# A change to a kernel

A Trainium2 kernel in raw Bass. Each change is traced through the code before it is run; then its result is given, and at the end why.

## The inputs

From the reference program:

~~~python
D_MODEL = 1024
BATCH = 1
SEQ = 512
DEPTH = 1
HEAD_DIM = 64
A_HEADS = 8
A_KV_HEADS = 2
A_WINDOW = 128
B_HEADS = 8
B_KV_GROUPS = 2
CMP_BLOCK = 32
CMP_STRIDE = 16
CMP_HIDDEN = 256
SLC_BLOCK = 64
SLC_TOPK = 16
NSA_WINDOW = 512
NUM_BUCKETS = 32
MAX_DISTANCE = 128
D_FF = 2816
CONV_WIDTH = 3
Q_BLOCK = 128
EPS = 1e-6
NEG = -1e30
BIG = 1e30
A_Q_DIM = A_HEADS * HEAD_DIM
A_KV_DIM = A_KV_HEADS * HEAD_DIM
B_Q_DIM = B_HEADS * HEAD_DIM
B_KV_DIM = B_KV_GROUPS * HEAD_DIM
B_GATE_DIM = 3 * B_HEADS
IN_SPLITS = (A_Q_DIM, A_KV_DIM, A_KV_DIM, B_Q_DIM, B_KV_DIM, B_KV_DIM, B_KV_DIM, B_KV_DIM, B_KV_DIM, B_KV_DIM, B_GATE_DIM, D_MODEL, D_MODEL)
IN_DIM = sum(IN_SPLITS)
IN_OFFSETS = tuple(int(o) for o in np.cumsum(IN_SPLITS)[:-1])
MEM_TOKENS = 256
ROPE_THETA = 10000.0
RMS_EPS = 1e-6
NEG_INF = -1e30
MLA_HEADS = 8
Q_LORA = 256
KV_LORA = 128
MLA_NOPE = 64
MLA_ROPE = 32
MLA_QK = MLA_NOPE + MLA_ROPE
MLA_V = 64
MLA_W = MLA_HEADS * MLA_V
DIFF_HEADS = 4
DIFF_D = 32
def setup_inputs(seed=0):
    out = dict(first_inputs(seed))
    for name, value in second_inputs(seed + 1).items():
        if name != "x":
            out[name + "_2"] = value
    return out
def setup_inputs(seed=0):
    import zlib
    import numpy as np
    out = dict(_drawn_inputs(seed))
    spreads = {}
    factors = {'norm_mix': 8.0,
     'attn_sinks': 8.0,
     'cmp_pos_k': 8.0,
     'norm_ffn': 3.42,
     'conv_b': 6.588,
     'norm_g_2': 8.0,
     'mla_q_norm_g_2': 8.0,
     'mla_kv_norm_g_2': 8.0,
     'mla_qn_g_2': 8.0,
     'mla_kn_g_2': 8.0,
     'diff_qn_g_2': 8.0,
     'diff_kn_g_2': 8.0,
     'diff_lambda_2': 3.683,
     'diff_subln_g_2': 8.0,
     'mem_norm_g_2': 8.0,
     'mem_qn_g_2': 8.0,
     'mem_kn_g_2': 8.0}
    for name, (base, spread) in spreads.items():
        noise = np.random.default_rng([zlib.crc32(name.encode()), seed]).standard_normal(out[name].shape)
        drawn = base * np.exp(spread * noise) if base else spread * noise
        out[name] = __import__('jax').numpy.asarray(drawn.astype(out[name].dtype))
    for name, factor in factors.items():
        out[name] = (out[name] * factor).astype(out[name].dtype)
    return out
~~~

## The kernel

This version passes the check below. Parts that the changes do not touch are left out, as marked.

~~~python
import math
import numpy as np
import concourse.bass as bass
from concourse import mybir
F = mybir.dt.float32
R = mybir.dt.float32r
I32 = mybir.dt.int32
ALU = mybir.AluOpType
ACT = mybir.ActivationFunctionType
AX = mybir.AxisListType
P = 128
SEQ = 512
# ... lines 13 to 15 left out
DH = 64
# ... lines 17 to 32 left out
GC = AHEAD + [u for i in range(-1, 7) for u in fills(i)]
# ... lines 34 to 51 left out
COL = {}
# ... lines 53 to 65 left out
class Chain:
    def __init__(self, eng, sem):
        self.eng, self.sem, self.n = eng, sem, 0
    def link(self, ins):
        self.n += 1
        ins.then_inc(self.sem, 1)
        self.eng.wait_ge(self.sem, self.n)
def build(nc, t, out):
    from contextlib import ExitStack
    ctx = ExitStack()
    with ctx:
        def sb(name, shape, dt=F):
            return ctx.enter_context(nc.sbuf_tensor(name, shape, dt))
        def sem(name):
            return ctx.enter_context(nc.semaphore(name))
        X = sb("X", [P, KT, SEQ])
        FX = sb("FX", [P, 8, SEQ])
# ... lines 83 to 94 left out
        CL = sb("CL", [P, NCOL])
# ... lines 96 to 107 left out
        PS = ctx.enter_context(nc.psum_tensor("PS", [P, 8, SEQ], F))
        tb_dram = nc.dram_tensor("bias_rows", [16, OH], F, kind="Internal").ap()
        bias_a = nc.dram_tensor("bias_a", [NH, P, 256], F, kind="Internal").ap()
        bias_b = nc.dram_tensor("bias_b", [NH, P, SEQ], F, kind="Internal").ap()
        bias_c = nc.dram_tensor("bias_c", [NH, P, CMP_W], F, kind="Internal").ap()
# ... lines 113 to 115 left out
        RT = sb("RT", [P, 10])
# ... lines 117 to 119 left out
        def hi(tile):
            return BHI[:, tile, :] if tile < 24 else HHI[:, tile - 24, :]
        def lo(tile):
            return BLO[:, tile, :] if tile < 24 else HLO[:, tile - 24, :]
        def part(w, tile):
            return (hi, lo)[w](tile)
# ... lines 126 to 133 left out
        ld_x = [sem(f"ld_x{j}") for j in range(4)]
        ld_cols, ld_small, ld_mem, ld_bias = sem("ld_cols"), sem("ld_small"), sem("ld_mem"), [sem("ld_bias0"), sem("ld_bias1")]
        ld_oh, ld_tbl, ld_cmp, st_rows, ld_w2 = sem("ld_oh"), sem("ld_tbl"), sem("ld_cmp"), sem("st_rows"), sem("ld_w2")
        raw_loaded = [sem("raw_loaded0"), sem("raw_loaded1")]
        split_hi, split_lo, unit_used = sem("split_hi"), sem("split_lo"), sem("unit_used")
        consts, dve_step, act_step = sem("consts"), sem("dve_step"), sem("act_step")
        n_sq, n_acc, n_tot, n_rin, n_rstd, n_hi, n_lo, scaled = [sem("norm_" + s) for s in
            ("sq", "acc", "tot", "rin", "rstd", "hi", "lo", "scaled")]
        SCALED = dict(proj=0, merge=11, ffn=19, z=19 + 2 * NF)
        ga_done, ga_sig, ua_half, ua_done, ld_xr = [sem(s) for s in ("ga_done", "ga_sig", "ua_half", "ua_done", "ld_xr")]
        spread, mem_sq = sem("spread"), sem("mem_sq")
        mem_hi, mem_lo = sem("mem_hi"), sem("mem_lo")
        mla_sq = sem("mla_sq")
        oh_mm, oh_ev, tbl_ready = sem("oh_mm"), sem("oh_ev"), sem("tbl_ready")
# ... lines 148 to 153 stand in the diff
            ("gelu_done", "gelu_t", "gelu_copied", "cmp_mm", "cmp_hi", "cmp_lo")]
        merge_act, merge_dve = sem("merge_act"), sem("merge_dve")
        x1_done, x2_done = sem("x1_done"), sem("x2_done")
        ffn_act, ffn_dve = sem("ffn_act"), sem("ffn_dve")
        h_tok, h_sq, h_v, h_rin, h_rs, h_nrm, h_tr, h_hi, h_lo = [sem("head_" + s) for s in
            ("tok", "sq", "v", "rin", "rs", "nrm", "tr", "hi", "lo")]
        z_done, lam_sum, lam_exp, vm_hi, vm_lo = [sem(s) for s in ("z_done", "lam_sum", "lam_exp", "vm_hi", "vm_lo")]
        y_out, stored = sem("y_out"), sem("stored")
        diag = sem("diag")
        ATT = {g: {s: sem(f"{g}_{s}") for s in
                   ("scores", "biased", "exped", "normed", "turned", "p_hi", "p_lo", "pv", "y_f", "y_hi", "y_lo")}
               for g in ("ab", "dm", "mla")}
        dm_sq, dm_tot, dm_rin, dm_rstd, dm_y, dm_hi, dm_lo, k_mm = [sem(s) for s in
            ("dm_sq", "dm_tot", "dm_rin", "dm_rstd", "dm_y", "dm_hi", "dm_lo", "k_mm")]
        DM_ORDER = [("mem", 0), ("diff", 0), ("diff", 1), ("mem", 1), ("diff", 2), ("diff", 3), ("mem", 2), ("mem", 3)]
        CAUSAL = dict(spans=[(0, 128), (0, 256), (0, 384), (0, 512)], place=[(0, 0), (2, 0), (0, 128), (1, 0)],
                      groups=[[1], [0, 2], [3]])
        WITH_CMP = dict(spans=CAUSAL["spans"] + [(0, 32)] * 4,
                        place=CAUSAL["place"] + [(2, 256 + 32 * q_) for q_ in range(4)], groups=[[1, 4, 5, 6, 7], [0, 2], [3]])
        WINDOW = dict(spans=[(0, 128), (0, 256), (128, 256), (256, 256)],
                      place=[(0, 0), (0, 128), (1, 0), (1, 256)], groups=[[0, 1], [2, 3]])
        MEMORY = dict(spans=[(0, 256)] * 4, place=[(0, 0), (0, 256), (1, 0), (1, 256)], groups=[[0, 1], [2, 3]])
# ... lines 176 to 181 stand in the diff
                return GROUP[name][1][m["n"] % 2]
            return PT_AB[m["i"] % 2] if m["i"] else 18
        def causal_kb(kb):
            return kb * P, SEQ
        def window_kb(kb):
            return kb * P, min(SEQ, kb * P + 2 * P)
        def vtok(w, b):
            v = cat(w, V_AT, 3).rearrange("p (t n) -> p t n", t=NT)
            return lambda kb: v[:, kb, b * P:(b + 1) * P]
        ab = []
# ... lines 192 to 209 stand in the diff
        for h in range(4):
            for m in range(2):
                f = 64 * (h % 2) + 32 * m
                rows = slice(f, f + 32)
                dv = [cat(w, DV, 2).rearrange("p (t n) -> p t n", t=NT) for w in (0, 1)]
                dm.append(dict(kind="bias", h=h, q=[part(w, DQ + h // 2)[rows] for w in (0, 1)],
                               k=[part(w, DK + h // 2)[rows] for w in (0, 1)],
                               v=[(lambda kb, w=w, h=h, dv=dv: dv[w][:, kb, (h // 2) * P:(h // 2 + 1) * P]) for w in (0, 1)],
                               nkb=4, kb=causal_kb, b0=[384 - 128 * q_ for q_ in range(4)], scale=32 ** -0.5,
                               y=h, rows=slice(64 * (h % 2), 64 * (h % 2) + 64), ytile=Y_DM + h // 2, ztile=4 + h // 2,
                               bank=6 + h % 2, first=m == 1, last=m == 1, mode=("hold", "sub")[m], diff=True, **CAUSAL))
        for h in range(4):
            rows = slice(64 * (h % 2), 64 * (h % 2) + 64)
            mk = [cat(w, MK, 1).rearrange("p (t n) -> p t n", t=2) for w in (0, 1)]
            mv = [cat(w, MV, 1).rearrange("p (t n) -> p t n", t=2) for w in (0, 1)]
            dm.append(dict(kind="bias", b0=[0, 0, 0, 0], h=h, q=[part(w, MQ + h // 2)[rows] for w in (0, 1)],
                           k=[mk[w][rows, h // 2, :] for w in (0, 1)],
                           v=[(lambda kb, w=w, h=h, mv=mv: mv[w][:, kb, (h // 2) * P:(h // 2 + 1) * P]) for w in (0, 1)],
                           nkb=2, kb=lambda kb: (0, SEQ), scale=64 ** -0.5, y=4 + h, rows=rows,
                           ytile=Y_DM + 2 + h // 2, ztile=6 + h // 2, bank=6 + h % 2, first=True, last=True, **MEMORY))
        dm = [m for n, h in DM_ORDER for m in (dm[2 * h:2 * h + 2] if n == "diff" else dm[8 + h:9 + h])]
        for n, m in enumerate([m for m in dm if m["last"]]):
            m["y"], m["bank"] = n, 6 + n % 2
        mla = []
        for h in range(NH):
            lv = [cat(w, LV, 4).rearrange("p (t n) -> p t n", t=NT) for w in (0, 1)]
            mla.append(dict(kind="bias", q=[part(w, LQ + h)[0:96] for w in (0, 1)],
                            k=[part(w, LK[h])[0:96] for w in (0, 1)],
                            v=[(lambda kb, w=w, h=h, lv=lv: lv[w][:, kb, (h // 2) * P:(h // 2 + 1) * P]) for w in (0, 1)],
                            nkb=4, kb=causal_kb, b0=[384 - 128 * q_ for q_ in range(4)], scale=96 ** -0.5,
                            y=h, rows=slice(64 * (h % 2), 64 * (h % 2) + 64), ytile=LQ + h // 2, ztile=h // 2,
                            bank=6 + h % 2, first=True, last=True, **CAUSAL))
        for maps in (ab, dm, mla):
            n = ng = nt = 0
            s_bank, t_bank = {}, {}
            for i, m in enumerate(maps):
                m["g0"], m["t0"] = ng, nt
                m["s_free"], m["t_free"] = [], []
                for g, qs in enumerate(m["groups"]):
                    b = m["place"][qs[0]][0]
                    m["s_free"].append(s_bank.get(b))
# ... lines 251 to 364 left out
        def _(sp):
            sp.dma_start(RAW[:, 0, :], t["wstream"][0]).then_inc(raw_loaded[0], 16)
            sp.dma_start(TBL[0:NBUCKET, :], t["table"]).then_inc(ld_tbl, 16)
            sp.dma_start(FX[0:NBUCKET + 1, :, :].rearrange("p a b -> p (a b)")[:, 0:OH], t["onehot"]).then_inc(ld_oh, 16)
            sp.dma_start(RAW[:, 1, :], t["wstream"][1]).then_inc(raw_loaded[1], 16)
            sp.dma_start(RW[:, :], bass.AP(t["rows"].tensor, 0, [[0, P], [1, NROW]])).then_inc(ld_small, 16)
            sp.dma_start(POS[:, :], t["pos"]).then_inc(ld_small, 16)
            w = t["wstream"]
            for c in range(2, UNIT["wout"] + 1):
# ... lines 374 to 378 left out
                elif c < UNIT["ua"]:
                    kind, n = GC[c - UNIT["gc"]]
# ... lines 381 to 409 left out
        def _(pool):
# ... lines 411 to 425 left out
            with pool.Fori(1, NU // 2) as i:
                for s in range(2):
                    pool.wait_ge(split_hi, 2 * i + (s + 1))
                    pool.tensor_tensor(WLO[:, s, :], RAW[:, s, :], WHI[:, s, :].bitcast(F), ALU.subtract).then_inc(split_lo, 1)
        @block.scalar
        def _(act):
            chain = Chain(act, act_step)
            def stream(c, n=0, i=0):
# ... lines 434 to 438 left out
                act.activation(WHI[:, c % 2, :], RAW[:, c % 2, :], ACT.Copy).then_inc(split_hi, 1)
            def used(c, n=0, i=0):
                act.wait_ge(unit_used, (c + 1) + n * i)
            def norm_tile(k, i, s, done=None):
# ... lines 443 to 449 left out
                act.activation(tile_at(HHI, i, s), x, ACT.Copy, scale=gain_at(NORM_GAIN[k], i, s)).then_inc(n_hi, 1)
                for m in range(per):
                    act.activation(SQ[(n + m) % 2], x, ACT.Square, scale=gain_at("g_final", i, s) if m else 1.0).then_inc(n_sq, 1)
# ... lines 453 to 462 left out
            for kt in range(KT):
                if kt % 2 == 0:
                    act.wait_ge(ld_x[kt // 2], 16)
                act.activation(HHI[:, kt, :], X[:, kt, :], ACT.Copy, scale=col("g_mix", kt)).then_inc(n_hi, 1)
            stream(1)
            for kt in range(KT):
                if kt == 2:
                    stream(2)
                    act.wait_ge(oh_mm, 1)
                    for b in range(5):
                        a, e = OH * b // 5, OH * (b + 1) // 5
                        ins = act.activation(FX[0:16, :, :].rearrange("p a b -> p (a b)")[:, a:e], PS[0:16, 2 + b, 0:e - a], ACT.Copy)
# ... lines 475 to 479 left out
            act.dma_start(tb_dram, FX[0:16, :, :].rearrange("p a b -> p (a b)")[:, 0:OH]).then_inc(st_rows, 16)
# ... lines 481 to 483 left out
            def bias_spread(h0, off, n, heads=NH):
                return bass.AP(tb_dram.tensor, h0 * OH + off + P - 1, [[OH, heads], [-1, P], [1, n]])
            u = UNIT["proj"]
            for c in range(13):
                if c >= 2:
# ... lines 489 to 495 stand in the diff
                if c in (5, 7):
                    half = (c - 5) // 2 * 4
                    act.dma_start(bias_b[half:half + 4], bias_spread(8 + half, OH_A, SEQ, 4)).then_inc(spread, 16)
                if c in (9, 10):
                    for pg in range(4 * (c - 9), 4 * (c - 9) + 4):
# ... lines 501 to 503 left out
            def bias_load(y):
                h = (y % 8 // 2) + 4 * (y % 2)
                n, src = (256, bias_a) if y < 8 else (SEQ, bias_b)
                act.dma_start(FX[:, 2 + y % 2, 0:n], src[h]).then_inc(ld_bias[y % 2], 16)
            u = UNIT["vtok"]
            act.wait_ge(n_rstd, 1)
            def blocks_high(w):
                act.wait_ge(cb_built, w + 1)
                act.activation(cat(0, CB[w], 4), PB[:, 0:2048], ACT.Copy).then_inc(cb_hi, 1)
# ... lines 513 to 517 left out
            for tk in range(NT):
                act.activation(vh[:, tk, :], PS[:, 4 + tk, 0:384], ACT.Copy, scale=RT[:, tk:tk + 1]).then_inc(v_hi, 1)
            for tk in range(NT):
                ins = act.activation(GATE[:, tk, :], PS[:, 4 + tk, 384:408], ACT.Sigmoid, scale=RT[:, tk:tk + 1])
# ... lines 522 to 535 left out
            def attention(name):
                maps, pts = GROUP[name]
                A = ATT[name]
                for i in range(-1, len(maps) + (3 if name == "dm" else 2)):
# ... lines 540 to 543 left out
                    if 0 <= i - 1 < len(maps) and maps[i - 1].get("mode") != "hold":
# ... lines 545 to 547 left out
                        if name == "ab" and i - 1 == 0:
                            used(gc_unit("cmp", 3))
                        if name == "ab" and i - 1 == 1:
                            act.wait_ge(A["pv"], 1)
                        if name == "ab" and i - 1 == 2:
                            used(gc_unit("cmp", 7))
                        pt = turned_slot(name, m)
                        for g, qs in enumerate(m["groups"]):
                            act.wait_ge(A["turned"], m["t0"] + g + 1)
                            for q in [q for q in qs if q <= 4]:
                                for to, src in turned_aps(m, pt, q, 0):
                                    ins = act.activation(to, src, ACT.Copy)
                            ins.then_inc(A["p_hi"], 1)
                    if name == "ab" and i == LAST_CMP + 2:
                        act.wait_ge(gelu_t, 1)
                        act.activation(FX[:, 7, :], PS[:, 2, :], ACT.Copy).then_inc(gelu_copied, 1)
# ... lines 564 to 572 stand in the diff
                            act.wait_ge(A["biased"], m["g0"] + g + 1)
                            for q in qs:
                                nk = m["spans"][q][1]
                                dst = prob_of(m, q)
                                ins = act.activation(dst, dst, ACT.Exp, bias=stat(m, NMAX)[:, q:q + 1], scale=-1.0,
                                                     accum_out=stat(m, SUM)[:, q:q + 1])
                        if m.get("sink"):
                            ins = act.activation(stat(m, SINK), stat(m, NMAX), ACT.Exp,
                                                 bias=row("sinks", 8)[:, m["h"]:m["h"] + 1])
                        ins.then_inc(A["exped"], 1)
                        if "bias" in m and m["last"] and m["bias"] + 1 < 16 and m["bias"] >= 1:
                            act.wait_ge(A["biased"], m["g0"])
                            bias_load(m["bias"] + 1)
                    if name == "ab":
                        for u in fills(i - 1):
                            stream(gc_unit(*u) + 2)
                    if name == "ab" and i == LAST_CMP + 1:
                        act.activation(FX[:, 6, :], PS[:, 2, :], ACT.Gelu_apprx_tanh).then_inc(gelu_done, 1)
                    if name == "ab" and UA_FILL.get(i - 1, 0) % 2:
                        stream(UNIT["ua"] + UA_FILL[i - 1] // 2 + 2)
                    if name == "ab" and i == 8:
                        for n in range(NH):
                            gate_a(n)
                    if tile is not None:
                        act.wait_ge(dm_y, tile + 1)
                        act.activation(hi(Y_DM + tile), YT, ACT.Copy).then_inc(dm_hi, 1)
                    if 0 <= i - 2 < len(maps) and maps[i - 2]["last"]:
                        m = maps[i - 2]
                        rows, yt = m["rows"], hi(m["ytile"])
                        act.wait_ge(A["pv"], m["n"])
                        if name == "ab":
                            act.activation(yt[rows, :], PS[rows, m["bank"], :], ACT.Copy).then_inc(A["y_hi"], 1)
                        elif m.get("diff"):
                            if m["h"] == 2:
                                act.wait_ge(dm_lo, 1)
                            act.activation(YT[rows, :], PS[rows, m["bank"], :], ACT.Copy).then_inc(A["y_hi"], 1)
# ... lines 609 to 611 left out
                        else:
                            act.wait_ge(A["y_f"], m["yf"])
                            act.activation(yt[rows, :], PS[rows, m["bank"], :], ACT.Copy).then_inc(A["y_hi"], 1)
            attention("ab")
            u = UNIT["merge"]
            for j in range(4):
                s = j % 2
                for e in range(2):
                    act.wait_ge(scaled, SCALED["merge"] + 2 * j + e + 1)
                    act.activation(FX[:, 2 * e + s, :], PS[:, 4 * s + e, :], ACT.Sigmoid).then_inc(merge_act, 1)
# ... lines 622 to 627 left out
                for e in range(2):
                    act.wait_ge(merge_dve, 6 * j + 3 + e)
                    act.activation(hi(14 + 2 * j + e), FX[:, 4 + 2 * e + s, :], ACT.Copy).then_inc(merge_act, 1)
                    act.dma_start(X[:, 2 * j + e, :], t["xT"][:, 2 * j + e, :]).then_inc(ld_xr, 16)
            def memory_high():
                used(UNIT["down"] + 21)
                for kt in range(KT):
                    act.activation(mem_part[0][:, kt, :], memx[:, 256 * kt:256 * kt + 256], ACT.Copy,
                                   scale=col("g_mem", kt)).then_inc(mem_hi, 1)
# ... lines 637 to 648 left out
            def ffn(i):
                for s in range(2):
                    pair = 2 * i + s
                    for e in range(2):
# ... lines 653 to 659 left out
                        act.activation(FX[:, 2 * e + s, :], PS[:, 2 * e + s, :], ACT.Identity,
                                       bias=cv[:, 3:4], scale=cv[:, 2:3]).then_inc(ffn_act, 1)
                    act.wait_ge(ffn_dve, 12 * i + (6 * s + 4))
                    act.activation(FX[:, 4 + s, :], FX[:, 2 + s, :], ACT.Silu).then_inc(ffn_act, 1)
                    act.wait_ge(ffn_dve, 12 * i + (6 * s + 5))
                    dst = hi(s) if isinstance(i, int) else BHI[:, bass.ds(pair, 1), :].rearrange("p a b -> p (a b)")
                    act.activation(dst, FX[:, 6 + s, :], ACT.Copy).then_inc(ffn_act, 1)
# ... lines 667 to 670 left out
            act.dma_start(FX[:, 0:4, :].rearrange("p a b -> p (a b)"), t["memT"]).then_inc(ld_mem, 16)
            stream_and_norm("down", 3, 2, x2_done, 0)
            act.wait_ge(ld_mem, 16)
            act.activation(FX[:, 4:8, :].rearrange("p a b -> p (a b)"), memx, ACT.Square).then_inc(mem_sq, 1)
# ... lines 675 to 677 left out
            def head_evac(k):
# ... lines 679 to 681 left out
                for tk in range(h["nt"]):
                    ins = act.activation(TOK[:, tk * h["n"]:(tk + 1) * h["n"]], PS[:, tk, 0:h["n"]], ACT.Copy,
                                         scale=RT[:, h["rt"] + tk:h["rt"] + tk + 1])
                    ins.then_inc(h_tok, 1)
            def head_square(k):
# ... lines 687 to 690 left out
                if "v" in h:
# ... lines 692 to 694 left out
                    act.activation(v, src, ACT.Copy).then_inc(h_v, 1)
# ... lines 696 to 699 left out
            def head_hi(k):
                h = HEADS[k]
                act.wait_ge(h_tr, k + 1)
                for j, tile in enumerate(h["tiles"]):
# ... lines 704 to 708 left out
                    else:
                        ins = act.activation(hi(tile)[0:w, :], PS[0:w, 4 + j, :], ACT.Copy,
                                             scale=CL[0:w, COL[h["gain_t"]]:COL[h["gain_t"]] + 1] if "gain_t" in h else 1.0)
# ... lines 712 to 735 left out
            act.activation(RSTD, PS[:, 6, :], ACT.Copy).then_inc(n_rstd, 1)
# ... lines 737 to 789 left out
            for z in range(8):
                act.wait_ge(scaled, SCALED["z"] + 1 + ZS.index(f"z{z}"))
                act.activation(FX[:, z, :], FX[:, z, :], ACT.Silu).then_inc(z_done, 1)
# ... lines 793 to 800 left out
            for tk in range(NT):
                act.activation(vh[:, tk, :], PS[:, (3, 4, 5, 2)[tk], :], ACT.Copy).then_inc(vm_hi, 1)
# ... lines 803 to 813 left out
        def _(dve):
            chain = Chain(dve, dve_step)
            link = chain.link
            def norm_tile(k, i, s):
                dve.wait_ge(n_hi, 2 * i + (8 * k + s + 1))
                dve.scalar_tensor_tensor(out=tile_at(HLO, i, s), in0=tile_at(X, i, s), scalar=gain_at(NORM_GAIN[k], i, s),
                                         in1=tile_at(HHI, i, s).bitcast(F), op0=ALU.mult, op1=ALU.subtract).then_inc(n_lo, 1)
# ... lines 821 to 830 left out
            def scale(bank):
                dve.tensor_tensor(PS[:, bank, :], PS[:, bank, :], RSTD, ALU.mult).then_inc(scaled, 1)
# ... lines 833 to 836 left out
            def weight_low(c):
                dve.wait_ge(split_hi, c + 1)
                dve.tensor_tensor(WLO[:, c, :], RAW[:, c, :], WHI[:, c, :].bitcast(F), ALU.subtract).then_inc(split_lo, 1)
            weight_low(0)
            dve.wait_ge(ld_cols, 16)
            for kt in range(KT):
                dve.wait_ge(n_hi, kt + 1)
                dve.scalar_tensor_tensor(out=HLO[:, kt, :], in0=X[:, kt, :], scalar=col("g_mix", kt),
                                         in1=HHI[:, kt, :].bitcast(F), op0=ALU.mult, op1=ALU.subtract).then_inc(n_lo, 1)
# ... lines 846 to 857 left out
            link(dve.tensor_tensor(CL[:, COL["g_2"]:COL["g_2"] + 8], CL[:, COL["g_2"]:COL["g_2"] + 8],
                                   CL[:, COL["g_final"]:COL["g_final"] + 8], ALU.mult))
            dve.wait_ge(n_rstd, 1)
            def low_from_psum(dst_lo, dst_hi, src):
                return dve.tensor_tensor(dst_lo, src, dst_hi.bitcast(F), ALU.subtract)
            for c in range(11):
# ... lines 864 to 870 stand in the diff
                dve.tensor_tensor(FX[:, c - 11, :], PS[:, c % 4, :], RSTD, ALU.mult).then_inc(proj_out, 1)
            dve.memset(MSK[0:31, 0:1], 0.0)
            cb = PB[:, 0:2048].rearrange("p (t g i) -> p t g i", t=16, g=2)
            dve.wait_ge(proj_out, 13)
            link(dve.memset(PB[:, 0:2048], 0.0))
            def blocks(w):
                for g in range(2):
                    rows = slice(64 * g, 64 * g + 64)
                    for par in range(2):
                        src = FX[rows, w, par:par + 1]
                        src = bass.AP(src.tensor, src.offset, [list(src.ap[0]), [2, 16], [16, N_CMP]])
                        pos = CL[rows, COL[("pos_k", "pos_v")[w]] + par:COL[("pos_k", "pos_v")[w]] + 32:2]
# ... lines 883 to 885 left out
            def blocks_low(w):
                dve.wait_ge(cb_hi, w + 1)
                dve.tensor_tensor(cat(1, CB[w], 4), PB[:, 0:2048], cat(0, CB[w], 4).bitcast(F),
                                  ALU.subtract).then_inc(cb_lo, 1)
# ... lines 890 to 897 left out
            for tk in range(NT):
                dve.wait_ge(v_hi, NT + 1)
                dve.scalar_tensor_tensor(out=vl[:, tk, :], in0=PS[:, 4 + tk, 0:384], scalar=RT[:, tk:tk + 1],
                                         in1=vh[:, tk, :].bitcast(F), op0=ALU.mult, op1=ALU.subtract).then_inc(v_lo, 1)
            blocks_low(1)
            dve.wait_ge(cb_built, 2)
            link(dve.memset(FX[:, 0, :], 0.0))
            gate_a(0, gc_unit("ga", 0))
            gate_a(1, gc_unit("ga", 1))
            def biased(A, m):
# ... lines 908 to 917 left out
                for g, qs in enumerate(m["groups"]):
                    dve.wait_ge(A["scores"], m["g0"] + g + 1)
# ... lines 920 to 922 left out
                        ins = dve.tensor_tensor_reduce(prob_of(m, q), PS[:, b, o:o + nk], bias_of(m, q), -m["scale"], init,
                                                       ALU.add, ALU.min, stat(m, NMAX)[:, q:q + 1])
                    ins.then_inc(A["biased"], 1)
            def normed(A, m):
# ... lines 927 to 932 left out
                if "cmp" in m:
                    c4 = stat(m, WT)[:, 4:8]
                    dve.tensor_tensor(c4, c4, GATE[:, :, m["cmp"]], ALU.mult).then_inc(dve_step, 1)
# ... lines 936 to 938 left out
                if "cmp" in m:
# ... lines 940 to 942 left out
                for qs in m["groups"]:
                    for q in qs:
                        if q >= 4:
# ... lines 946 to 948 left out
                            continue
                        ap = prob_of(m, q)
                        w = stat(m, WT)[:, q:q + 1]
                        if m.get("mode") == "sub":
                            o = PB[:, (1 - m["i"] % 2) * 1280:(2 - m["i"] % 2) * 1280][:, m["p"][q]:m["p"][q] + m["spans"][q][1]]
# ... lines 954 to 960 left out
            def attention(name):
                maps, pts = GROUP[name]
                A = ATT[name]
                for i in range(-1, len(maps) + (2 if name == "ab" else 3)):
                    steps = [(biased, i + 1), (normed, i)]
                    for f, j in (steps[::-1] if name == "dm" else steps):
                        if 0 <= j < len(maps):
                            f(A, maps[j])
# ... lines 969 to 976 stand in the diff
                    tile = diff_tile(maps, i - 4)
                    if tile is not None:
                        dve.wait_ge(dm_rstd, tile + 1)
                        link(dve.scalar_tensor_tensor(out=YT, in0=YT, scalar=col("subln"), in1=YSQ,
                                                      op0=ALU.mult, op1=ALU.mult))
                        dve.scalar_tensor_tensor(out=YT, in0=YT, scalar=1.0 - LAM_INIT, in1=FX[:, 4 + tile, :],
                                                 op0=ALU.mult, op1=ALU.mult).then_inc(dm_y, 1)
                    if 0 <= i - 3 < len(maps) and "yf" in maps[i - 3]:
                        m = maps[i - 3]
                        rows = m["rows"]
                        dve.wait_ge(A["y_hi"], m["y"] + 1)
                        low_from_psum(lo(m["ytile"])[rows, :], hi(m["ytile"])[rows, :], PS[rows, m["bank"], :]).then_inc(A["y_lo"], 1)
                    if 0 <= i - 1 < len(maps) and maps[i - 1].get("mode") != "hold":
                        m = maps[i - 1]
                        pt = turned_slot(name, m)
                        for g, qs in enumerate(m["groups"]):
                            dve.wait_ge(A["p_hi"], m["t0"] + g + 1)
                            for q in [q for q in qs if q < 4]:
                                for (to_lo, src), (to_hi, _) in zip(turned_aps(m, pt, q, 1), turned_aps(m, pt, q, 0)):
                                    ins = low_from_psum(to_lo, to_hi, src)
                            ins.then_inc(A["p_lo"], 1)
                    if name == "ab":
# ... lines 999 to 1004 stand in the diff
                            dve.wait_ge(unit_used, UNIT["ua"] + n // 2 + 1)
                        else:
                            dve.wait_ge(ua_half, n // 2 + 1)
                        dve.wait_ge(ga_sig, n + 1)
                        dve.tensor_tensor(X[:, n, :], PS[:, ua_bank(n), :], X[:, n, :], ALU.mult).then_inc(ua_done, 1)
                    if tile is not None:
                        dve.wait_ge(dm_hi, tile + 1)
                        low_from_psum(lo(Y_DM + tile), hi(Y_DM + tile), YT).then_inc(dm_lo, 1)
                    if 0 <= i - 2 < len(maps) and maps[i - 2]["last"]:
                        m = maps[i - 2]
                        rows, yh, yl = m["rows"], hi(m["ytile"]), lo(m["ytile"])
                        ps = PS[rows, m["bank"], :]
                        if name == "ab":
                            dve.wait_ge(A["y_hi"], m["y"] + 1)
                            low_from_psum(yl[rows, :], yh[rows, :], ps).then_inc(A["y_lo"], 1)
                        elif not m.get("diff"):
                            dve.wait_ge(A["pv"], m["n"])
                            dve.tensor_tensor(ps, ps, FX[rows, m["ztile"], :], ALU.mult).then_inc(A["y_f"], 1)
# ... lines 1023 to 1028 left out
            attention("ab")
            def rope_angles():
# ... lines 1031 to 1037 left out
                for n, dst, shift in ((1, COS, 0.25), (2, SIN, 0.0)):
                    turns, r = KR[:, :, 16:32], dst[:, :, 16:32]
                    link(dve.tensor_scalar(turns, ang, 1.0 / (2 * math.pi), shift, ALU.mult, ALU.add))
                    link(dve.tensor_scalar(turns, turns, magic, magic, ALU.add, ALU.subtract))
# ... lines 1042 to 1048 left out
            for j in range(4):
# ... lines 1050 to 1069 left out
                for e in range(2):
                    dve.wait_ge(merge_act, 4 * j + 3 + e)
                    n = 14 + 2 * j + e
                    low_from_psum(lo(n), hi(n), FX[:, 4 + 2 * e + s, :]).then_inc(merge_dve, 1)
            def memory_low():
                for kt in range(KT):
                    dve.wait_ge(mem_hi, kt + 1)
                    dve.scalar_tensor_tensor(out=mem_part[1][:, kt, :], in0=memx[:, 256 * kt:256 * kt + 256],
                                             scalar=col("g_mem", kt), in1=mem_part[0][:, kt, :].bitcast(F),
                                             op0=ALU.mult, op1=ALU.subtract).then_inc(mem_lo, 1)
# ... lines 1080 to 1099 left out
            def ffn(i):
                for s in range(2):
# ... lines 1102 to 1118 left out
                    dve.tensor_tensor(FX[:, 6 + s, :], FX[:, 4 + s, :], FX[:, s, :], ALU.mult).then_inc(ffn_dve, 1)
# ... lines 1120 to 1124 left out
                    low_from_psum(l_, h_, FX[:, 6 + s, :]).then_inc(ffn_dve, 1)
# ... lines 1126 to 1138 left out
            def head_norm(k):
# ... lines 1140 to 1169 left out
                if h["rope"] is not None:
                    o, g, w, f = h["rope"]
                    for tk in range(nt):
# ... lines 1173 to 1175 left out
                        for e in range(2):
                            half = slice(8 * e, 8 * e + 8)
                            dve.tensor_tensor(a[:, half], v[:, half], TURN_C[:, e, tk, None, :].broadcast_to([P, 8, 32]), ALU.mult)
                        for e in range(2):
                            half = slice(8 * e, 8 * e + 8)
# ... lines 1181 to 1262 left out
            def z_scale(z, bank):
                dve.wait_ge(unit_used, UNIT["zq"] + ZQ.index(f"z{z}") + 1)
                dve.tensor_tensor(FX[:, z, :], PS[:, bank, :], RSTD, ALU.mult).then_inc(scaled, 1)
# ... lines 1266 to 1308 left out
            for tk in range(NT):
                dve.wait_ge(vm_hi, tk + 1)
                low_from_psum(vl[:, tk, :], vh[:, tk, :], PS[:, (3, 4, 5, 2)[tk], :]).then_inc(vm_lo, 1)
# ... lines 1312 to 1314 left out
        def _(pe):
# ... lines 1316 to 1343 left out
            for c in range(13):
                if c >= 4:
                    pe.wait_ge(proj_out, c - 3)
# ... lines 1347 to 1380 left out
            def compress(n):
                c, w = gc_unit("cmp", n), n // 4
# ... lines 1383 to 1390 left out
            def gc(kind, n):
                if kind == "ga":
# ... lines 1393 to 1395 left out
            pe.wait_ge(proj_out, 13)
            for kind, n in AHEAD:
                gc(kind, n)
            pe.wait_ge(v_lo, 4)
            pe.wait_ge(v_hi, 5)
            def compressed(step):
                if step == LAST_CMP + 1:
                    pe.wait_ge(gelu_done, 1)
                    for j in range(4):
                        ins = pe.transpose(PS[:, 2, j * P:(j + 1) * P], FX[:, 6, j * P:(j + 1) * P], IDN[:, :])
                    ins.then_inc(gelu_t, 1)
                else:
                    pe.wait_ge(gelu_copied, 1)
                    pe.wait_ge(ld_w2, 16)
                    gt = FX[:, 7, :].rearrange("p (w h n) -> p w h n", w=2, h=2)
                    for c in range(2):
                        pe.matmul(PS[:, 2, 0:P], W2[:, 0, c, :], gt[:, 0, c, :], start=c == 0, stop=c == 1)
                    for g in range(2):
                        for c in range(2):
                            ins = pe.matmul(PS[0:32, 2, P + 64 * g:P + 64 * g + 64], gt[:, 1, c, 64 * g:64 * g + 32],
# ... lines 1416 to 1421 stand in the diff
                        pe.wait_ge(A[name], value)
# ... lines 1423 to 1431 stand in the diff
                pr = prob(m)
                for g, qs in enumerate(m["groups"]):
                    pe.wait_ge(A["normed"], m["t0"] + g + 1)
                    if m["t_free"][g]:
                        pe.wait_ge(A["p_lo"], m["t_free"][g])
                    elif "bias" in m:
                        pe.wait_ge(ga_done, 1 if m.get("sink") else 8)
                    for q in qs:
                        if q >= 4:
                            if q == 4:
                                ins = pe.transpose(PS[:, 5, 256:384], prob_cmp(m), IDN[:, :])
                            continue
                        (b, o), (k0, nk) = m["place"][q], m["spans"][q]
                        for j in range(nk // P):
# ... lines 1446 to 1448 left out
            def values(name, A, m, pts):
# ... lines 1450 to 1462 left out
                if m["first"] and name == "ab" and y > 8:
                    pe.wait_ge(ua_done, y - 8)
                pt = turned_slot(name, m)
                for kb in range(m["nkb"]):
                    q0, q1 = m["kb"](kb)
                    ins = three(PS[:, m["bank"], q0:q1], [m["v"][w](kb) for w in (0, 1)],
                                [turned_block(m, pt, kb, w) for w in (0, 1)],
                                m["first"] and kb == 0, m["last"] and kb == m["nkb"] - 1, skip_group_check=True)
                for q in range(NT if "cmp" in m else 0):
# ... lines 1472 to 1514 left out
            def up_a(A, i):
                if i in UA_FILL:
                    n = UA_FILL[i]
                    c = UNIT["ua"] + n // 2
                    if n == 7:
                        pe.wait_ge(A["biased"], ab[-1]["g1"])
                    else:
                        pe.wait_ge(A["y_lo"], 8 + n)
                    half = 4 * (n % 2)
                    unit_T(c, ua_bank(n), lambda j: (hi(j - half), lo(j - half)),
                           subs=range(half, half + 4)).then_inc(unit_used if n % 2 else ua_half, 1)
# ... lines 1526 to 1530 left out
            for j in range(4):
# ... lines 1532 to 1536 left out
                else:
                    pe.wait_ge(ATT["ab"]["y_lo"], 16)
# ... lines 1539 to 1704 left out
def kernel(**inputs):
# ... lines 1706 to 1720 left out
    qa, ka, va, qb, kc, vc, ksl, vsl, kw, vw, gn, ga, gb = [w[:, off[i]:off[i + 1]] for i in range(13)]
# ... lines 1722 to 1756 left out
    rows = np.concatenate([a["mla_qn_g_2"][0], a["mla_kn_g_2"][0], a["diff_qn_g_2"][0], a["diff_kn_g_2"][0],
# ... lines 1758 to 1774 left out
~~~

## The check

Each version is built for the chip and then run in the instruction-level simulator with its race detector on. The run must end, and the outputs must be finite and agree with the reference within bounds. A version can fail by a data race, a semaphore race, a deadlock, NaN or inf, wrong values, a read of memory that it has not written, or a refusal by the build. The simulator fills memory that was never written with NaN and refuses most reads of bytes that still belong to an earlier tile.

## Change 1, to the kernel above

~~~diff
--- before.py
+++ after.py
@@ -148,6 +148,7 @@
         ang_ready = sem("ang_ready")
         sin_ready = sem("sin_ready")
         proj_hi, proj_out = sem("proj_hi"), sem("proj_out")
+        late_hi, late_lo = sem("late_hi"), sem("late_lo")
         v_hi, v_lo = sem("v_hi"), sem("v_lo")
         cb_built, cb_hi, cb_lo = sem("cb_built"), sem("cb_hi"), sem("cb_lo")
         gelu_done, gelu_t, gelu_copied, cmp_mm, cmp_hi, cmp_lo = [sem(s) for s in
@@ -176,6 +177,10 @@
         V_AT = 11
         PT_AB = (14, 18)
         KC = 0
+        K_AT = {8: (8, 23), 9: (9, 8), 10: (10, 23)}
+        LATE_K = 6
+        def key_raw(tile):
+            return FX[64 * (tile - 9):64 * (tile - 9) + 64, 5, :]
         CB = (18, 14)
         def turned_slot(name, m):
             if name != "ab":
@@ -192,18 +197,17 @@
         heads = [(0, r, g) for r in range(4) for g in range(2)] + [(1, r, g) for r in range(4) for g in range(2)]
         for y, (blk, r, g) in enumerate(heads):
             rows = slice(g * DH, g * DH + DH)
-            q = [part(w, 4 * blk + r)[rows] for w in (0, 1)]
-            base = dict(q=q, y=y, rows=rows, ytile=4 * blk + r, bank=6 + y % 2, bias=y, h=4 * g + r, scale=DH ** -0.5)
+            base = dict(qs=part(g, 4 * blk + r), y=y, rows=rows, ytile=4 * blk + r, bank=6 + y % 2, bias=y, h=4 * g + r, scale=DH ** -0.5)
             if blk == 0:
-                ab.append(dict(base, kind="bias", k=[part(w, 8)[rows] for w in (0, 1)], v=[vtok(w, 0) for w in (0, 1)],
+                ab.append(dict(base, kind="bias", ks=[part(w, K_AT[8][g]) for w in (0, 1)], v=[vtok(w, 0) for w in (0, 1)],
                                nkb=4, kb=window_kb, b0=[128, 0, 0, 0], sink=True, first=True, last=True, **WINDOW))
             else:
                 for b, tile in ((1, 9), (2, 10)):
-                    ab.append(dict(base, kind="bias", k=[part(w, tile)[rows] for w in (0, 1)],
+                    ab.append(dict(base, kind="bias", ks=[part(w, K_AT[tile][g]) for w in (0, 1)],
                                    v=[vtok(w, b) for w in (0, 1)], nkb=4, kb=causal_kb,
                                    b0=[384 - 128 * q_ for q_ in range(4)], gate=12 * g + 3 * r + b,
                                    first=b == 1, last=b == 2, **(WITH_CMP if b == 1 else CAUSAL)))
-                ab[-2].update(cmp=12 * g + 3 * r, kc=[part(w, 22)[rows, KC:KC + 32] for w in (0, 1)])
+                ab[-2].update(cmp=12 * g + 3 * r, kcs=[part(w, 22)[:, KC + 32 * g:KC + 32 * g + 32] for w in (0, 1)])
         DQ, DK, DV, MQ, MK, MV, Y_DM, PT_DM, CQ, CKV = 20, 8, 10, 22, 12, 13, 20, (0, 1280), (16, 15), 14
         LQ, LK, LV, PT_L = 0, (16, 17, 18, 19, 29, 30, 31, 15), 8, (0, 1280)
         dm = []
@@ -489,7 +493,17 @@
                     stream(u + c + 2)
                 if c < 11:
                     act.wait_ge(scaled, c + 1)
-                    act.activation(hi(c), PS[:, c % 4, :], ACT.Copy).then_inc(proj_hi, 1)
+                    ps = PS[:, c % 4, :]
+                    if c < 8:
+                        act.activation(hi(c)[0:64, :], ps[0:64, :], ACT.Copy)
+                        act.activation(lo(c)[64:128, :], ps[64:128, :], ACT.Copy).then_inc(proj_hi, 1)
+                    else:
+                        for g in range(2 if c == 8 else 1):
+                            for half in (slice(0, 64), slice(64, 128)):
+                                ins = act.activation(hi(K_AT[c][g])[half, :], ps[64 * g:64 * g + 64, :], ACT.Copy)
+                        if c > 8:
+                            ins = act.activation(key_raw(c), ps[64:128, :], ACT.Copy)
+                        ins.then_inc(proj_hi, 1)
                 if c == 3:
                     act.wait_ge(st_rows, 16)
                     act.dma_start(bias_a, bias_spread(0, 0, 256)).then_inc(spread, 16)
@@ -564,9 +578,16 @@
                     if name == "ab" and i == LAST_CMP + 3:
                         act.wait_ge(cmp_mm, 1)
                         for g in range(2):
-                            half = slice(64 * g, 64 * g + 64)
-                            ins = act.activation(hi(22)[half, KC:KC + 32], PS[half, 2, 64 * g:64 * g + 32], ACT.Copy)
+                            kc = slice(KC + 32 * g, KC + 32 * g + 32)
+                            for half in (slice(0, 64), slice(64, 128)):
+                                ins = act.activation(hi(22)[half, kc], PS[64 * g:64 * g + 64, 2, 64 * g:64 * g + 32], ACT.Copy)
                         ins.then_inc(cmp_hi, 1)
+                    if name == "ab" and i == LATE_K:
+                        act.wait_ge(A["scores"], ab[8]["g0"])
+                        for tile in (9, 10):
+                            for half in (slice(0, 64), slice(64, 128)):
+                                ins = act.activation(hi(K_AT[tile][1])[half, :], key_raw(tile), ACT.Copy)
+                            ins.then_inc(late_hi, 1)
                     if i + 1 < len(maps):
                         m = maps[i + 1]
                         for g, qs in enumerate(m["groups"]):
@@ -864,7 +885,16 @@
                 dve.wait_ge(unit_used, UNIT["proj"] + c + 1)
                 scale(c % 4)
                 dve.wait_ge(proj_hi, c + 1)
-                low_from_psum(lo(c), hi(c), PS[:, c % 4, :]).then_inc(proj_out, 1)
+                ps = PS[:, c % 4, :]
+                if c < 8:
+                    low_from_psum(hi(c)[64:128, :], hi(c)[0:64, :], ps[0:64, :])
+                    low_from_psum(lo(c)[0:64, :], lo(c)[64:128, :], ps[64:128, :]).then_inc(proj_out, 1)
+                else:
+                    for g in range(2 if c == 8 else 1):
+                        rows = slice(64 * g, 64 * g + 64)
+                        for half in (slice(0, 64), slice(64, 128)):
+                            ins = low_from_psum(lo(K_AT[c][g])[half, :], hi(K_AT[c][g])[rows, :], ps[rows, :])
+                    ins.then_inc(proj_out, 1)
             dve.wait_ge(st_rows, 16)
             for c in (11, 12):
                 dve.wait_ge(unit_used, UNIT["proj"] + c + 1)
@@ -969,8 +999,9 @@
                     if name == "ab" and i == LAST_CMP + 3:
                         dve.wait_ge(cmp_hi, 1)
                         for g in range(2):
-                            half = slice(64 * g, 64 * g + 64)
-                            low_from_psum(lo(22)[half, KC:KC + 32], hi(22)[half, KC:KC + 32], PS[half, 2, 64 * g:64 * g + 32])
+                            rows, kc = slice(64 * g, 64 * g + 64), slice(KC + 32 * g, KC + 32 * g + 32)
+                            for half in (slice(0, 64), slice(64, 128)):
+                                low_from_psum(lo(22)[half, kc], hi(22)[rows, kc], PS[rows, 2, 64 * g:64 * g + 32])
                         for q in range(NT):
                             ins = dve.tensor_copy(v_cmp(q)[32 * q:32 * q + 32, :], PS[0:32, 2, P:2 * P])
                         ins.then_inc(cmp_lo, 1)
@@ -999,6 +1030,15 @@
                         for kind, n in fills(i - 1):
                             if kind == "ga":
                                 gate_a(n, gc_unit("ga", n))
+                    if name == "ab" and i == LATE_K:
+                        for tile in (9, 10):
+                            dve.wait_ge(late_hi, tile - 8)
+                            raw = key_raw(tile)
+                            rows = slice(64 * (tile - 9), 64 * (tile - 9) + 64)
+                            for half in (slice(0, 64), slice(64, 128)):
+                                ins = dve.tensor_tensor(lo(K_AT[tile][1])[half, :], raw, hi(K_AT[tile][1])[rows, :].bitcast(F),
+                                                        ALU.subtract)
+                            ins.then_inc(late_lo, 1)
                     if name == "ab" and i - 1 in UA_FILL:
                         n = UA_FILL[i - 1]
                         if n % 2:
@@ -1416,6 +1456,8 @@
                                             W2[:, 1, c, 0:64], start=c == 0, stop=c == 1)
                     ins.then_inc(cmp_mm, 1)
             def scores(A, m):
+                if "qs" in m and m["i"] in (10, 11):
+                    pe.wait_ge(late_lo, m["i"] - 9)
                 for g, qs in enumerate(m["groups"]):
                     if m["s_free"][g]:
                         name, value = m["s_free"][g]
@@ -1423,9 +1465,15 @@
                     elif m.get("sink"):
                         pe.wait_ge(ga_done, 2)
                     for q in qs:
+                        (b, o), (k0, nk) = m["place"][q], m["spans"][q]
+                        if "qs" in m:
+                            a = m["qs"][:, q % 4 * P:(q % 4 + 1) * P]
+                            keys = m["kcs"] if q >= 4 else [x[:, k0:k0 + nk] for x in m["ks"]]
+                            pe.matmul(PS[:, b, o:o + nk], a, keys[0], start=True, stop=False)
+                            ins = pe.matmul(PS[:, b, o:o + nk], a, keys[1], start=False, stop=True)
+                            continue
                         a = [x[:, q % 4 * P:(q % 4 + 1) * P] for x in m["q"]]
-                        (b, o), (k0, nk) = m["place"][q], m["spans"][q]
-                        keys = m["kc"] if q >= 4 else [x[:, k0:k0 + nk] for x in m["k"]]
+                        keys = [x[:, k0:k0 + nk] for x in m["k"]]
                         ins = three(PS[:, b, o:o + nk], a, keys, True, True)
                     ins.then_inc(A["scores"], 1)
             def turn(A, m):
~~~

### Trace

1. Hunks in order.
 - New semaphores `late_hi` and `late_lo`.
 - New `K_AT`, `LATE_K = 6`, and `key_raw` (FX slot 5, rows 0-63 for tile 9, rows 64-127 for tile 10).
 - The `ab` maps take `qs` (one packed tile), `ks` and `kcs`, each spanning 128 rows.
 - ACT projection evacuation writes the packed q, the doubled keys and `key_raw`.
 - ACT at `LAST_CMP + 3` doubles the compressed keys in tile 22, columns 0-63. ACT at i = 6 rewrites hi(8) and hi(23).
 - DVE mirrors all three for the low parts.
 - PE `scores` waits `late_lo` for maps 10 and 11 and issues two matmuls instead of `three`.

2. Packed layout, c = 0.
 - ACT puts head-group 0's high part in hi(0)[0:64] and group 1's high part in lo(0)[64:128].
 - DVE puts group 0's low part in hi(0)[64:128] and group 1's in lo(0)[0:64].
 - So `part(g, tile)` is [high; low] for g=0 and [low; high] for g=1.
 - Keys hold the same 64 rows in both halves, so row order does not matter. `keys[0]` gives (qh+ql)·kh and `keys[1]` gives (qh+ql)·kl. The sum is the full product, with ql·kl as an extra term. Values agree.

3. Counts and order in projection.
 - `proj_hi` rises once per c, on the last ACT instruction: the second copy for c<8, the fourth for c=8, and `key_raw` for c=9 and 10.
 - DVE waits `proj_hi >= c+1` and then increments `proj_out` once, on its last subtract. PE reuses bank c%4 after `proj_out >= c-3`, so both engines' reads have ended. ACT and VectorE are strict FIFO queues, and every read and write before the incrementing instruction is on the same engine.
 - DVE's SBUF input for c=8, g=1 is hi(23)[64:128] with ps[64:128]. ACT wrote both halves of hi(23), so the rows match.

4. Legality.
 - Each of these subtracts has one PSUM and one SBUF input, within the Trainium skill's limit of one PSUM tensor input for VectorE.
 - Outputs start at partition 0 or 64 with 64 rows. ACT's shifted copies are of the same form.
 - The late subtract has two SBUF inputs. Tile 9 uses FX[0:64,5] with hi(8)[0:64]; tile 10 uses FX[64:128,5] with hi(23)[64:128]. Could they start in different quadrants, the hang the Trainium skill warns of on VectorE? No: `rows` follows the same 64*(tile-9) as `key_raw`.
 - Matmul operands come only from hi/lo tiles, the same storage as before. `key_raw` never reaches PE.

5. Does the y write destroy a live query?
 - `ytile` equals the q tile. Head g=0's y goes to hi[0:64] and lo[0:64], and lo[0:64] now holds group 1's ql. Before the change it did not.
 - Block 0, r=0: map 0's y is written at step 2. In step 2 ACT first waits `biased` for map 3, and DVE runs `biased` on map 3 first; that waits `scores` of map 3. MATMULs complete in program order, so map 1's scores have ended.
 - Block 1, r=0: group 0's last map is 9, with y at step 11. Group 1 uses q in maps 10 and 11. In step 11 both engines have passed `biased` of map 12, which follows scores of 12 and so of 11.
 - r=3: group 0's last map is 21, y at step 23. There i+1 = 24 is out of range, but step 22 handled map 23, the last reader of that query.
 - Group 1's y goes to rows 64-127 of hi and lo. Those held group 0's ql and group 1's own qh, both spent. The final layout of y is unchanged, so `up_a` still reads proper hi/lo tiles.

6. Late keys.
 - Maps 0-7 read tiles 8 and 23 (the window key, g=0 and g=1). Maps 8 and 9 are g=0 and read 9 and 10. Map 10 is g=1, b=1 and reads tile 8 refilled; map 11 reads tile 23 refilled.
 - ACT at i=6 waits `scores >= ab[8]["g0"]`, which is all groups of maps 0-7. It then writes hi(8) (`late_hi` 1) and hi(23) (`late_hi` 2).
 - DVE waits `late_hi >= tile - 8`, values 1 and 2, and increments `late_lo` to 1 and 2. PE waits `late_lo >= m["i"] - 9`, again 1 and 2.
 - DVE's overwrite of lo(8) and lo(23) is behind ACT's wait on the scores, so the old readers have ended. Maps 14, 15 and later g=1 maps follow on the PE queue.

7. Can ACT's read of `key_raw` at i=6 be stale, being same-engine? The write raised `proj_hi`, DVE waited it before `proj_out`, PE waited `proj_out >= 13` before attention, and ACT waits `scores`. That chain closes it.

8. Deadlock at i=6?
 - ACT waits for map 7's scores just before its exps of map 7, which need `biased`, hence those same scores. The new wait asks for nothing that the step did not already need, apart from the second group arriving slightly earlier.
 - WINDOW's two groups use banks 0 and 1. DVE's `biased` of map 7 comes first in its step and does not need ACT's exps of map 7.
 - DVE's wait on `late_hi` comes after `biased(7)`, `normed(6)` and `p_lo` of map 5. The visible ACT order satisfies it.
 - The PE step order is left out; every printed partner is consistent.

9. Compressed keys.
 - ACT copies PS[64g:64g+64, 2, 64g:64g+32] to both halves of hi(22), columns 32g..32g+31. DVE reads hi(22)[rows, kc] and writes both halves of lo(22). `kcs` reads exactly those 32 columns over 128 rows.
 - `cmp_hi` and `cmp_lo` still rise once each, after the last instruction.

10. Are the new homes free?
 - FX slot 5: the startup rows span OH, evacuated through five banks of at most 512, so slots 0-4. Projections 11 and 12 use slots 0 and 1, bias loads 2 and 3, gelu 6 and 7. The target of the `ld_cmp` load is left out.
 - Tile 23: V occupies 11-13, the CB and turned slots 14-21, and compressed keys 22. No printed line touches 23 before `MQ = 22` in the later stage.
 - Tile 22, columns 32-63: `v_cmp` is left out. The memset of FX slot 0 to zero, 512 columns for four 128-wide blocks, fits its home being there.

11. Remaining key names. `m["q"]` and `m["k"]` are now read only when `qs` is absent; the `dm` and `mla` maps still define them. `qs` in the map does not clash with the loop variable. WINDOW and CAUSAL carry no such key.

12. Weighing. No fault follows from the printed lines. The riskiest new access is the y write over group 1's packed low query, closed by `biased(i+1)` coming first in each step. What remains is unseen use of FX slot 5 or tile 23. The forecast is a pass.

Verdict before the run: it passes the check (chance of passing: 84 in 100).

### Result

The version deadlocked.

~~~text
DeadlockException: Deadlock detected!
simulate(): machine quiescent with 26 timeline(s) still parked — deadlock:
  core 0 I-129: parked on SemWait { wait: SyncWait { sync_type: semaphore, id: 117, ant_name: Some("split_lo"), wait_mode: sem_ge_imm, wait_value: Some(36), wait_reg: None }, receive_overhead_ns: 0 }
  core 0 I-2459: parked on SemWait { wait: SyncWait { sync_type: semaphore, id: 221, ant_name: Some("dm_hi"), wait_mode: sem_ge_imm, wait_value: Some(11), wait_reg: None }, receive_overhead_ns: 7 }
  core 0 I-276: parked on SemWait { wait: SyncWait { sync_type: semaphore, id: 116, ant_name: Some("split_hi"), wait_mode: sem_ge_reg, wait_value: None, wait_reg: Some("Pool_tmp_273") }, receive_overhead_ns: 35 }
  core 0 I-5434: parked on SemWait { wait: SyncWait { sync_type: semaphore, id: 184, ant_name: Some("ab_biased"), wait_mode: sem_ge_imm, wait_value: Some(17), wait_reg: None }, receive_overhead_ns: 29 }
[cut]
~~~

## Trying a fix

The printed `dm_hi` wait for 11 names a `dm` semaphore, yet `ab_biased` 17, the first group of map 8, is still awaited. In VectorE's `attention`, `tile = diff_tile(maps, i - 4)` serves `if tile is not None` later in the same step. Change 1 puts `for tile in (9, 10):` between them. At `i == LATE_K`, `tile` leaves that loop as 10, so VectorE waits `dm_hi` >= 11 in step 6 and never reaches `biased` of map 8 in step 7. ScalarE's added loop has the same slip: its later guard then waits `dm_y` >= 11, presumably in the cut text; its `tile` is likely set in a left-out line. The `split_hi` and `split_lo` waits follow from these stops. Both loops need a name of their own; weakening the guards would endanger the real `dm` handshake.

~~~diff
--- before.py
+++ after.py
@@ -585,7 +585,7 @@
                     if name == "ab" and i == LATE_K:
                         act.wait_ge(A["scores"], ab[8]["g0"])
-                        for tile in (9, 10):
+                        for late in (9, 10):
                             for half in (slice(0, 64), slice(64, 128)):
-                                ins = act.activation(hi(K_AT[tile][1])[half, :], key_raw(tile), ACT.Copy)
+                                ins = act.activation(hi(K_AT[late][1])[half, :], key_raw(late), ACT.Copy)
                             ins.then_inc(late_hi, 1)
                     if i + 1 < len(maps):
@@ -1032,10 +1032,10 @@
                                 gate_a(n, gc_unit("ga", n))
                     if name == "ab" and i == LATE_K:
-                        for tile in (9, 10):
-                            dve.wait_ge(late_hi, tile - 8)
-                            raw = key_raw(tile)
-                            rows = slice(64 * (tile - 9), 64 * (tile - 9) + 64)
+                        for late in (9, 10):
+                            dve.wait_ge(late_hi, late - 8)
+                            raw = key_raw(late)
+                            rows = slice(64 * (late - 9), 64 * (late - 9) + 64)
                             for half in (slice(0, 64), slice(64, 128)):
-                                ins = dve.tensor_tensor(lo(K_AT[tile][1])[half, :], raw, hi(K_AT[tile][1])[rows, :].bitcast(F),
+                                ins = dve.tensor_tensor(lo(K_AT[late][1])[half, :], raw, hi(K_AT[late][1])[rows, :].bitcast(F),
                                                         ALU.subtract)
                             ins.then_inc(late_lo, 1)
~~~

With `late` as the loop name, `tile` keeps the value from `diff_tile`, likely None throughout `ab`, so neither engine enters the `dm` branch at step 6. Outside that branch no semaphore count, address or buffer changes, and `late_hi` and `late_lo` still reach 2. What the deadlock may have hidden is a left-out use of FX slot 5 or tile 23, or a race at the doubled keys. The printed waits order those keys, so a pass is likely. Chance of passing: 85 in 100.

The patched version passed the check.

The pass, with the patched version not run on a chip, confirms that the rebound `tile` was the fault and that the late-key handshake and doubled keys hold under this check. It is a cure: only the stray instructions of the rebound guards go, no wait that the kernel needs is loosened, and nothing of the change is given up. The two renames were tested only together, so neither is proven alone. That `diff_tile` gives None throughout `ab`, and where ScalarE sets its `tile`, were guesses at left-out lines; the `dm_y` wait stands in no printed message.

## Why change 1 failed

The deciding rule is Python scoping, and it comes from the code alone: a `for` target is an ordinary local of the enclosing function and keeps its last value after the loop. Before the change nothing printed between the setting of `tile` and its guards rebound it. The emitted waits are unsatisfiable, so a chip would hang too, which the Trainium skill's page on debugging hangs lists as a usual cause; not run there.

The trace in hindsight. Step 8 failed. It claimed "every printed partner is consistent" after checking only what the new block's own waits need, and assumed that the rest of the step was emitted as before. Step 6 ran the same loop by hand, with "`late_hi` 1" and "`late_hi` 2", but never asked what `tile` held afterwards.

VectorE's body prints the assignment above the insertion and the guard below it; ScalarE prints the later use as well. Step 11 looked at name clashes but considered only `qs` and the map keys.

Step 12's claim that "No fault follows from the printed lines" was false for the same reason. Its remaining worry, unseen use of FX slot 5 or tile 23, was not the fault. The patched version, which differs only in the loop name, passed the check. The packed layout, the late-key counts and the y-write ordering in steps 2, 5 and 6 agree with that pass.

To carry over. When a change inserts Python code into a long body that emits instructions, look up each name that it binds, loop targets included, above and below the insertion. A later `if tile is not None` on a rebound name can emit waits that the new code never mentions.
